# A change to a kernel

A Trainium2 kernel in raw Bass. Each change is traced through the code before it is run; then its result is given, and at the end why.

## The inputs

From the reference program:

~~~python
D_MODEL = 1024
BATCH = 1
SEQ = 1024
DEPTH = 1
DEC_BATCH = 1
DEC_SEQ = 64
PAST_LEN = 256
CHUNK = 64
D_MIX = D_MODEL
HEAD_DIM = 64
N_HEADS = (D_MIX // 2) // HEAD_DIM
N_KV_HEADS = 2
WINDOW = 128
N_PREV_CHUNKS = WINDOW // CHUNK
C_CONV = D_MIX - N_HEADS * HEAD_DIM
CONV_WIDTH = 31
N_GROUPS = 4
EXPERTS_PER_GROUP = 8
N_EXPERTS = N_GROUPS * EXPERTS_PER_GROUP
TOP_K = 2
D_EXPERT = D_MODEL // 2
PLE_DIM = 256
MOE_BLOCK = 128
EPS = 1e-6
Q_W = N_HEADS * HEAD_DIM
KV_W = N_KV_HEADS * HEAD_DIM
D_IN = Q_W + 2 * KV_W + 2 * C_CONV
IN_SPLITS = (Q_W, Q_W + KV_W, Q_W + 2 * KV_W, Q_W + 2 * KV_W + C_CONV)
kernel_name = 'hybrid_swa_conformer_hmoe_stream_step'
~~~

The reference program's inputs, by name, type and shape:

~~~text
x_prompt: float32 [1, 1024, 1024]
x_sample: float32 [1, 64, 1024]
p_prompt: float32 [1, 1, 1024, 256]
p_sample: float32 [1, 1, 64, 256]
cache_k: float32 [1, 1, 128, 2, 64]
cache_v: float32 [1, 1, 128, 2, 64]
state_conv: float32 [1, 1, 30, 512]
g_mix: float32 [1, 1024]
w_in: float32 [1, 1024, 1792]
g_q: float32 [1, 64]
g_k: float32 [1, 64]
sinks: float32 [1, 8]
w_dw: float32 [1, 31, 512]
b_dw: float32 [1, 512]
g_cn: float32 [1, 512]
b_cn: float32 [1, 512]
w_pw: float32 [1, 512, 512]
b_pw: float32 [1, 512]
g_oa: float32 [1, 512]
g_oc: float32 [1, 512]
w_out: float32 [1, 1024, 1024]
g_ffn: float32 [1, 1024]
w_coarse: float32 [1, 1024, 4]
b_coarse: float32 [1, 4]
w_fine: float32 [1, 4, 1024, 8]
b_fine: float32 [1, 4, 8]
w_e_gate: float32 [1, 32, 1024, 512]
w_e_up: float32 [1, 32, 1024, 512]
w_e_down: float32 [1, 32, 512, 1024]
g_ple: float32 [1, 1024]
w_ple_gate: float32 [1, 1024, 1024]
w_ple_proj: float32 [1, 256, 1024]
~~~

## The kernel

This version passes the check below. Parts that the changes do not touch are left out, as marked.

~~~python
from contextlib import ExitStack
import concourse.bass as bass
from concourse import mybir
ALU = mybir.AluOpType
ACT = mybir.ActivationFunctionType
AX = mybir.AxisListType
F32 = mybir.dt.float32
F32R = mybir.dt.float32r
BF16 = mybir.dt.bfloat16
I32 = mybir.dt.int32
P = 128
D = 1024
SEQ, SAMPLE = 1024, 64
TOKENS = SEQ + SAMPLE
NT = SEQ // P + 1
TS = NT - 1
KD = D // P
HD = 64
NH, NKV = 8, 2
QW, KVW = NH * HD, NKV * HD
C = 512
# ... lines 22 to 31 left out
PLE = 256
EPS = 1e-6
NEG = -1e30
CH = 2048
# ... lines 36 to 43 left out
def rows_of(t):
    return P if t < TS else SAMPLE
def build_step(nc, a, o):
    ctx = ExitStack()
    with ctx:
        def sem(name):
            return ctx.enter_context(nc.semaphore(name))
        CONST, B_SIZE = 1524, 8576
        RAW_MOE = 6 * CH
        mem = ctx.enter_context(nc.sbuf_tensor("mem", [P, CONST + NT * D + RAW_MOE + B_SIZE], F32))
# ... lines 54 to 56 left out
        ps = ctx.enter_context(nc.psum_tensor("ps", [P, 8, 512], F32))
# ... lines 58 to 62 left out
        def bank(b, n=512):
            return ps[:, b, 0:n]
        def banks2(b):
            return ps[:, b:b + 2, :].rearrange("p b n -> p (b n)")
        ident = take(P)
# ... lines 68 to 95 left out
        R = take(NT * D).rearrange("p (t n) -> p t n", t=NT)
# ... lines 97 to 101 left out
        S = take(4 * 2 * P)
        qT = take(NH * P)
        pT = take(D)
# ... lines 105 to 112 left out
        raw = [mem[:, A0 + CH * i:A0 + CH * (i + 1)] for i in range(6)]
        B0 = top[0] = A0 + RAW_MOE
        xb = [take(D) for _ in range(2)]
        gmix = take(D)
# ... lines 117 to 128 left out
        top[0] = B0 + 2 * D
        scr = take(2 * C)
        bpw, goc = take(C), take(C)
        gffn = take(D)
        hb = [take(D) for _ in range(2)]
        hT = take(D)
# ... lines 135 to 163 left out
        assert top[0] - NT * EPG >= B0 + 2 * D
        assert top[0] <= B0 + B_SIZE, top[0] - B0
        top[0] = B0
        xs = [take(D) for _ in range(2)]
        th = take(DE)
        y = take(D)
        graw = take(CH)
        wproj = take(CH)
        assert top[0] <= B0 + B_SIZE
        raw += [graw, wproj]
        top[0] = A0
        yb = [[take(D) for _ in range(2)] for _ in range(3)]
        xn3 = [take(D) for _ in range(2)]
        fin = [take(D) for _ in range(2)]
# ... lines 178 to 187 stand in the diff
        s_ld = sem("small_inputs_in")
        s_st = sem("conv_state_in")
# ... lines 190 to 201 left out
        s_xl = sem("x_lo")
        s_z = sem("projected")
# ... lines 204 to 227 left out
        s_zk = sem("last_glu_products")
        s_zero = sem("conv_pads_zero")
# ... lines 230 to 242 stand in the diff
        s_crs = sem("conv_rstd")
        s_cn = sem("conv_normed")
# ... lines 245 to 256 left out
        s_x1 = sem("mixer_residual")
# ... lines 258 to 262 left out
        s_hT = sem("hT_ready")
        s_rl = sem("router_products")
        s_lg = sem("router_logits")
# ... lines 266 to 269 left out
        s_mraw = [sem(f"expert_chunk_in_{c}") for c in range(6)] + [sem("spilled_down_in")] * 2
# ... lines 271 to 290 left out
        s_go = sem("pool_passed")
        g_idx, g_gath, g_use = sem("ovf_indices"), sem("ovf_gathered"), sem("ovf_chunk_used")
# ... lines 293 to 299 stand in the diff
        s_3r = sem("x2_rstd")
        s_3n = sem("x2_normed")
# ... lines 302 to 305 left out
        s_3th = sem("ple_tanh")
        s_3pt = sem("p_transposed")
        s_3pT = sem("pT3_ready")
        s_3p = sem("ple_proj_products")
        s_3m = sem("ple_gated")
# ... lines 311 to 323 left out
        PW0 = KD * GLU0
        glu, qkv_w = ([(w_in[:, 2 * i:2 * i + 2, GLU0:], 2 * i * D) for i in range(4)],
                      [(w_in[:, 2 * i:2 * i + 2, 0:GLU0], 2 * i * GLU0) for i in range(4)])
        mixer_chunks = glu + qkv_w[0:1] + [(w_pw, PW0)] + qkv_w[1:4] + [(w_out[:, 2 * i:2 * i + 2, :], 2 * i * D) for i in range(4)]
# ... lines 328 to 330 left out
        def chunk_buffer(j):
# ... lines 332 to 341 left out
            return raw1[i].rearrange("p (a n) -> p a n", n=D), s_raw[i], 1 if j < 2 else 6 + (j - 9) // 2
# ... lines 343 to 352 left out
        def mixer_hi(eng, j):
# ... lines 354 to 356 left out
            nc.scalar.activation(chunk_view(j, 0), buffer, ACT.Copy).then_inc(s_whi, 1)
        def lo_part(which, out, hi, full):
            return which.tensor_tensor(out, full, hi.bitcast(F32), ALU.subtract)
# ... lines 360 to 364 left out
        def split_product(out, act_hi, act_lo, w_at, first, last):
            nc.tensor.matmul(out, act_hi, whl[:, 0, w_at], start=first, stop=False)
            nc.tensor.matmul(out, act_hi, whl[:, 1, w_at], start=False, stop=False)
            return nc.tensor.matmul(out, act_lo, whl[:, 0, w_at], start=False, stop=last)
# ... lines 369 to 371 left out
            return a["x_prompt"][0, t * P:(t + 1) * P, :] if t < TS else a["x_sample"][0]
        def x_phase(t):
# ... lines 374 to 379 stand in the diff
            with eng.If(count > 2):
                with eng.Fori(1, NOVF - 1) as j:
                    with eng.If(count > j + 1):
                        block_of(j)
        gbuf = [graw, raw[4], raw[5]]
# ... lines 385 to 405 left out
        def _(sp):
            def load_x(n):
                t = n % NT
                if n >= 2:
                    if n < 20:
                        sp.wait_ge(s_xt, 2 * n - 2)
                    else:
                        sp.wait_ge(s_x1, n - 19)
                sp.dma_start(xb[n % 2][0:rows_of(t), :], x_phase(t) if n < NT else x_source(t)).then_inc(s_x[n % 2], 16)
# ... lines 415 to 443 left out
            for row, name in enumerate(("b_dw", "g_cn", "b_cn")):
                sp.dma_start(taps_in[TAPS + row:TAPS + row + 1, :], a[name]).then_inc(s_st, 16)
            sp.dma_start(vb[:, 3, :], a["cache_v"][0, 0].rearrange("t g d -> t (g d)")).then_inc(s_cv, 16)
            for n in range(2, 2 * NT):
# ... lines 448 to 475 left out
                if n == NT + 1:
# ... lines 477 to 483 left out
                    sp.dma_start(o["new_conv_sample"][0, 0], u2[SAMPLE - HALO:SAMPLE, :]).then_inc(s_uos, 16)
# ... lines 485 to 506 left out
            def expert_chunk(e, c):
                w = (gate_v, gate_v, up_v, up_v, down_v, down_v)[c]
                w = w[e] if isinstance(e, int) else w[bass.ds(e, 1)].rearrange("e a b -> (e a) b")
                w = w.rearrange("(p k) n -> p k n", p=P)
# ... lines 511 to 520 stand in the diff
                if t == 0:
                    for c in (0, 1):
                        sp.wait_ge(s_wlv, SPLIT_JOBS - c)
                        sp.dma_start(raw_view(c), expert_chunk(0, c)).then_inc(s_mraw[c], 16)
                sp.wait_ge(s_h, t + 1)
                sp.dma_start(H[t * P:(t + 1) * P], hb[t % 2]).then_inc(s_hst[t % 2], 16)
# ... lines 527 to 532 stand in the diff
            for c in range(4):
                load_expert_chunk(1, c, job(0, c) + 1)
# ... lines 535 to 543 left out
            for c in (4, 5):
                sp.dma_start(raw[c + 2].rearrange("p (k n) -> p k n", k=2), expert_chunk(spilled, c)).then_inc(s_mraw[c + 2], 16)
            w_gate = a["w_ple_gate"][0].rearrange("(k p) n -> p k n", p=P)
# ... lines 547 to 554 stand in the diff
                    sp.wait_ge(g_use, 6 * j + c + 1)
                    sp.dma_start(gbuf[c % 3].rearrange("p (k n) -> p k n", k=4 if c < 4 else 2), expert_chunk(e, c)).then_inc(g_raw[c % 3], 16)
            n_ovf = sp.value_load(novf[0:1, 0:1].bitcast(I32), min_val=0, max_val=NOVF)
# ... lines 558 to 581 stand in the diff
                    sp.wait_ge(s_3f, q + 1)
                    dst = o["y_prompt"][0, q * P:(q + 1) * P] if q < TS else o["y_sample"][0]
# ... lines 584 to 587 left out
        def _(pool):
            last_pow = []
            def rstd(dst, src, scale, signal, count, eps=EPS):
# ... lines 591 to 594 left out
                link(pool, "pool", nc.gpsimd.tensor_scalar(ms[:, 0:n], src, scale, eps, ALU.mult, ALU.add))
                nc.gpsimd.tensor_tensor(dst, ms[:, 0:n], neghalf[:, 0:n], ALU.pow).then_inc(signal, 1)
            link(pool, "pool", nc.gpsimd.memset(ident, 0.0))
            nc.gpsimd.affine_select(out=ident, in_=ident, compare_op=ALU.not_equal, fill=1.0, base=0,
# ... lines 599 to 602 left out
            def x_rstd(n):
                pool.wait_ge(s_ss, n + 1)
                if n < NT:
                    rstd(rsx[:, n:n + 1], ssx[:, n:n + 1], 4.0 / D, s_rs, n + 1, 4.0 * EPS)
                else:
                    rstd(rs2[:, n - NT:n - NT + 1], ss2[:, n - NT:n - NT + 1], 1.0 / D, s_rs, n + 1)
            def sample_taps(first, last):
# ... lines 610 to 618 left out
                if first < TAPS <= last:
                    pool.sem_inc(s_convs, 1)
            def conv_neg_mean(i):
                pool.wait_ge(s_cs, i + 1)
                at = slice(2 * i, min(2 * i + 2, NT))
                nc.gpsimd.tensor_scalar(nmean[:, at], nmean[:, at], -1.0 / C, None, ALU.mult).then_inc(s_cnm, 1)
            def conv_rstd(i):
                at = slice(2 * i, min(2 * i + 2, NT))
# ... lines 627 to 658 left out
            for t in range(NT):
                pool.wait_ge(s_hs, t + 1)
                pool.wait_ge(s_h, t)
                rstd(r1, ss1, 1.0 / D, s_hr, t + 1)
# ... lines 663 to 677 left out
            def gather(b, signal):
                nc.gpsimd.indirect_dma_start(out=xs[b], out_offset=None, in_=H,
                                             in_offset=bass.IndirectOffsetOnAxis(ap=idxg_cur[b].bitcast(I32), axis=0),
                                             bounds_check=TOKENS - 1, oob_is_err=False).then_inc(signal, 16)
            def scatter(b, signal):
                nc.gpsimd.indirect_dma_start(out=Y, out_offset=bass.IndirectOffsetOnAxis(ap=idxs_cur[b].bitcast(I32), axis=0),
                                             in_=y, in_offset=None, bounds_check=2 * TOKENS - 1,
# ... lines 685 to 748 left out
        def _(act):
            def square_sum(src, junk, out, signal):
                nc.scalar.activation(junk, src, ACT.Square, accum_out=out).then_inc(signal, 1)
# ... lines 752 to 759 left out
            def x_hi(n, half, b):
                act.wait_ge(s_xt, 2 * n + half + 1)
                nc.scalar.activation(ahl[:, n % 2, 0, half * C:(half + 1) * C], bank(b), ACT.Copy).then_inc(s_xh, 1)
# ... lines 763 to 770 left out
            for t in range(NT):
# ... lines 772 to 777 left out
                nc.scalar.activation(pT[:, 0:C], bank(3 + 2 * (t % 2)), ACT.Tanh).then_inc(s_th, 1)
                if t == 0:
                    act.wait_ge(s_stt, 1)
                    nc.scalar.activation(uT[:, :, 0:HALO], ps[:, 7, 0:KC * HALO].rearrange("p (c n) -> p c n", c=KC),
                                         ACT.Copy).then_inc(s_stt, 1)
                    nc.scalar.activation(kcache[0:HD, :], ps[0:HD, 7, KC * HALO:KC * HALO + NKV * P], ACT.Copy).then_inc(s_stt, 1)
                    nc.scalar.activation(convw.rearrange("p c j -> p (c j)"), ps[:, 7, TAPS_AT:TAPS_AT + KC * CROWS], ACT.Copy).then_inc(s_stt, 1)
                    nc.scalar.activation(lnh, ps[:, 7, TAPS_AT:TAPS_AT + KC * CROWS].rearrange("p (c j) -> p c j", c=KC)[:, :, TAPS + 1:CROWS],
                                         ACT.Copy, scale=0.5).then_inc(s_stt, 1)
            def phases_in_place(k):
                act.wait_ge(s_Ut, k + 1)
                nc.scalar.activation(U[:, 4 * k:4 * k + 4, BACK:BACK + P], bank(4 + k % 2).rearrange("p (g n) -> p g n", g=4),
                                     ACT.Copy).then_inc(s_U, 1)
# ... lines 791 to 795 left out
            nc.scalar.activation(uT[:, :, HALO:HALO + SAMPLE], bank(6).rearrange("p (c n) -> p c n", c=KC)[:, :, 0:SAMPLE],
                                 ACT.Copy).then_inc(s_uT, 1)
            for j in range(4, J_OUT):
                mixer_hi(act, j)
            def square_qk(t):
# ... lines 801 to 805 left out
                nc.scalar.activation(qkn[:, 0:QW + KVW], banks2(2)[:, 0:QW + KVW], ACT.Square).then_inc(s_sq, 1)
                nc.scalar.activation(vb[:, t % 3, :], banks2(2)[:, QW + KVW:GLU0], ACT.Copy).then_inc(s_v, 1)
            def exps(t, hf):
                act.wait_ge(s_nm, 2 * t + hf + 1)
                lo = P if t == 0 else 0
# ... lines 811 to 815 left out
            def pt_copy(t, hf):
                act.wait_ge(s_pt, 2 * t + hf + 1)
                lo = P if t == 0 else 0
                act_out = pT.rearrange("p (h k) -> p h k", h=4)[:, :, lo:2 * P]
                nc.scalar.activation(act_out, banks2(4).rearrange("p (h k) -> p h k", h=4)[:, :, lo:2 * P], ACT.Copy).then_inc(s_pT, 1)
# ... lines 821 to 826 left out
            def conv_tanh(u):
# ... lines 828 to 830 left out
                if u < 8:
                    c = u % 4
                    nc.scalar.activation(c_t[u % 4], bank(2 + u % 2), ACT.Tanh, bias=lnh[:, c, 1:2], scale=lnh[:, c, 0:1]).then_inc(s_cth, 1)
                else:
                    for c in range(KC):
                        at = slice(c * P, (c + 1) * P)
                        nc.scalar.activation(c_t[0][:, at], bank(0)[:, at], ACT.Tanh, bias=lnh[:, c, 1:2], scale=lnh[:, c, 0:1]).then_inc(s_cth, 1)
            def swish_hi(u):
                act.wait_ge(s_c2, u + 1)
                nc.scalar.activation(swish_at(u)[0], c_t[u % 4], ACT.Copy).then_inc(s_ch, 1)
            square_qk(0)
            for t in range(NT + 1):
# ... lines 843 to 846 left out
                if t < NT:
                    act.wait_ge(s_qkt, t + 1)
                    nc.scalar.activation(qT[0:HD, :], banks2(4)[0:HD, :], ACT.Copy).then_inc(s_qT, 1)
                    src = ps[0:HD, 6, 0:NKV * P].rearrange("p (g k) -> p g k", g=NKV)
                    nc.scalar.activation(kTb[0:HD, t % 2, :, P:2 * P], src, ACT.Copy).then_inc(s_kT, 1)
                    if t < TS - 1:
                        nc.scalar.activation(kTb[0:HD, (t + 1) % 2, :, 0:P], src, ACT.Copy).then_inc(s_kT, 1)
                    if t == TS - 1:
                        nc.scalar.activation(kTb[0:HD, (t + 1) % 2, :, 0:P], kcache[0:HD, :].rearrange("p (g k) -> p g k", g=NKV),
                                             ACT.Copy).then_inc(s_kT, 1)
# ... lines 857 to 873 left out
                if t == TS:
                    act.wait_ge(s_ut, 2)
                    nc.scalar.activation(R[0:SAMPLE, TS, C:2 * C], bank(0)[0:SAMPLE, :], ACT.Copy).then_inc(s_uT, 1)
# ... lines 877 to 883 left out
                if t >= 1:
                    act.wait_ge(s_oe, t)
                    act.wait_ge(s_ors, t - 1)
                    if t == 1:
                        act.wait_ge(s_uos, 16)
# ... lines 889 to 912 left out
            for t in range(NT + 2):
# ... lines 914 to 916 left out
                if t >= 2:
                    if t >= 3:
                        act.wait_ge(s_rl, t - 2)
                    for h in range(2):
                        act.wait_ge(s_ht, 2 * (t - 2) + h + 1)
                        nc.scalar.activation(hT[:, (1 - h) * C:(2 - h) * C], bank(7 - h), ACT.Copy).then_inc(s_hT, 1)
                if t < NT:
                    act.wait_ge(s_x1, t + 1)
# ... lines 925 to 934 stand in the diff
                    act.wait_ge(s_use, used)
                nc.scalar.activation(whl[:, 0, slot * CH:(slot + 1) * CH], raw[c], ACT.Copy).then_inc(s_mhi, jobs)
            def slots_hi(b, count):
                act.wait_ge(s_xst, count)
                nc.scalar.activation(ahl[:, b, 0, :], banks2(0), ACT.Copy).then_inc(s_xsh, 1)
            def gate_tanh(used, turned):
# ... lines 941 to 943 left out
                nc.scalar.activation(th, bank(2), ACT.Tanh, scale=0.5).then_inc(s_mth, 1)
            def hidden_hi(count):
                act.wait_ge(s_mht, count)
                nc.scalar.activation(hhl[:, 0, :], bank(4), ACT.Copy).then_inc(s_hh, 1)
            def out_left(b, used, scattered, indexed):
# ... lines 949 to 953 left out
                    act.wait_ge(s_idx, indexed)
                nc.scalar.activation(y[:, 0:C], bank(5), ACT.Copy, scale=w_cur[b]).then_inc(s_y0, 1)
# ... lines 956 to 961 stand in the diff
            act.wait_ge(s_idx0, 4)
            act.sem_inc(s_idx, 2)
# ... lines 964 to 975 left out
            for i, c in enumerate((4, 5)):
# ... lines 977 to 985 left out
            def ovf_block(j):
                act.wait_ge(g_pe, 2 * j + 1)
                nc.scalar.activation(xs[1], banks2(0), ACT.Copy).then_inc(g_act, 1)
                act.wait_ge(g_use, 6 * j + 5)
                nc.scalar.activation(th, bank(2), ACT.Tanh, scale=0.5).then_inc(g_act, 1)
                act.wait_ge(g_pe, 2 * j + 2)
                nc.scalar.activation(xs[0][:, 0:DE], bank(4), ACT.Copy).then_inc(g_act, 1)
# ... lines 993 to 995 left out
            def x2_square(t):
# ... lines 997 to 999 left out
                square_sum(R[:, t, :], junk_of(th, D), ssx[:, t:t + 1], s_3s)
            def x2_hi(t):
# ... lines 1002 to 1013 stand in the diff
            x2_square(2)
            for t in range(NT):
                if t >= 1:
# ... lines 1017 to 1030 stand in the diff
                link(dve, "dve", ins)
            def dve_chunk(j):
# ... lines 1033 to 1040 left out
            def x_lo(n, half, b):
                dve.wait_ge(s_xh, 2 * n + half + 1)
                at = slice(half * C, (half + 1) * C)
                lo_part(nc.vector, ahl[:, n % 2, 1, at], ahl[:, n % 2, 0, at], bank(b)).then_inc(s_xl, 1)
# ... lines 1045 to 1063 left out
            def conv_out(q):
# ... lines 1065 to 1069 left out
                for i in range(4):
                    g = slice(i * CG, (i + 1) * CG)
# ... lines 1072 to 1085 left out
            chain(nc.vector.tensor_reduce(same, ident.rearrange("p (s c) -> p c s", s=PH), AX.X, ALU.add))
# ... lines 1087 to 1113 left out
            def qk_norm(t):
# ... lines 1115 to 1117 left out
                nc.vector.tensor_tensor(qkn[:, 0:QW + KVW].rearrange("p (h d) -> p h d", d=HD),
                                        banks2(2)[:, 0:QW + KVW].rearrange("p (h d) -> p h d", d=HD),
# ... lines 1120 to 1122 left out
            def biased(t, hf):
                lo = P if t == 0 else 0
# ... lines 1125 to 1127 left out
                hs = slice(4 * hf, 4 * hf + 4)
                s = S.rearrange("p (h k) -> p h k", h=4)[:, :, lo:2 * P]
                nc.vector.scalar_tensor_tensor(s, banks2(6).rearrange("p (h k) -> p h k", h=4)[:, :, lo:2 * P],
                                               HD ** -0.5, bias[:, hs, lo:2 * P], ALU.mult, ALU.add).then_inc(s_sb, 1)
# ... lines 1132 to 1172 left out
            def swish_lo(u):
                dve.wait_ge(s_ch, u + 1)
                hi, lo = swish_at(u)
                lo_part(nc.vector, lo, hi, c_t[u % 4]).then_inc(s_cl, 1)
# ... lines 1177 to 1242 left out
            for t in range(NT + 2):
# ... lines 1244 to 1246 left out
                if t < NT:
                    dve.wait_ge(s_w, t + 1)
                    dve.wait_ge(s_x[t % 2], 16 * ((2 * NT + t) // 2 + 1))
                    nc.vector.tensor_tensor(R[:, t, :], banks2(2 + 2 * (t % 2)), xb[t % 2], ALU.add).then_inc(s_x1, 1)
                if t >= 2:
                    dve.wait_ge(s_rl, t - 1)
                    nc.vector.tensor_tensor(lg[:, t - 2, :], bank(6, NR), rbias, ALU.add).then_inc(s_lg, 1)
                if t < NT:
# ... lines 1255 to 1258 left out
                    dve.wait_ge(s_x1, t + 1)
# ... lines 1260 to 1272 left out
            dve.wait_ge(s_lg, NT)
# ... lines 1274 to 1365 left out
            chain(nc.vector.tensor_scalar(eb[:, 0:NBLK], ids, float(TOKENS), -float(TOKENS), ALU.is_gt, ALU.mult))
            chain(nc.vector.tensor_tensor(tmp48, tmp48, eb[:, 0:NBLK], ALU.add))
            nc.vector.tensor_copy(idx_gather.bitcast(I32), tmp48).then_inc(s_tab, 1)
            def expert_lo(J, slot, c, jobs=1):
                dve.wait_ge(s_mhi, J + 1)
                at = slice(slot * CH, (slot + 1) * CH)
                lo_part(nc.vector, whl[:, 1, at], whl[:, 0, at], raw[c]).then_inc(s_mlv, jobs)
            def slots_lo(b, count):
                dve.wait_ge(s_xsh, count)
                lo_part(nc.vector, ahl[:, b, 1, :], ahl[:, b, 0, :], banks2(0)).then_inc(s_xsl, 1)
# ... lines 1376 to 1422 left out
            def ovf_block(j):
# ... lines 1424 to 1431 left out
                nc.vector.tensor_scalar(y, banks2(5), w_cur[0], None, ALU.mult).then_inc(g_dve, 1)
# ... lines 1433 to 1445 left out
            def x2_lo(t):
                for h in range(2):
                    dve.wait_ge(s_3h, 2 * t + h + 1)
                    at = slice(h * C, (h + 1) * C)
# ... lines 1450 to 1457 stand in the diff
                nc.vector.scalar_tensor_tensor(fin[t % 2], tg[t % 2], 0.5, R[:, t, :], ALU.mult, ALU.add).then_inc(s_3f, 1)
            add_experts(0)
# ... lines 1460 to 1474 left out
        def _(pe):
            def strided_transposes(half, src, b, n):
                for i in range(4):
                    k = 4 * half + i
                    last = nc.tensor.transpose(ps[:, b, i * P:(i + 1) * P], src.rearrange("p (c k) -> p c k", k=n)[:, :, k], ident)
                return last
            def transposes(n, half, src, b, free=None):
                for i in range(4):
                    k = 4 * half + i
                    last = nc.tensor.transpose(ps[:, b, i * P:(i + 1) * P], src[:, k * P:(k + 1) * P], ident)
# ... lines 1485 to 1487 left out
            def x_transpose(n, half, b, src):
                pe.wait_ge(*x_normed(n))
                pe.wait_ge(s_xl, 2 * n + half if n > NT else max(0, 2 * n + half - 1))
                transposes(n, half, src, b).then_inc(s_xt, 1)
# ... lines 1492 to 1494 left out
            for t in range(NT):
# ... lines 1496 to 1504 left out
                for k in range(KD):
                    if t == 0 and k % 2 == 0:
                        weights_ready(pe, k // 2)
                    if k % 4 == 0:
                        pe.wait_ge(s_xl, 2 * t + k // 4 + 1)
                    hi, lo = act_tile(t % 2, k)
                    for n in range(2):
                        last = split_product(bank(zb + n), hi, lo, slice(k * D + n * C, k * D + (n + 1) * C), k == 0, k == KD - 1)
# ... lines 1513 to 1519 left out
                if t == 0:
                    pe.wait_ge(s_st, 16 * 7)
                    for c in range(KC):
                        nc.tensor.transpose(ps[:, 7, c * HALO:(c + 1) * HALO], S[0:HALO, c * P:(c + 1) * P], ident[0:HALO, 0:HALO])
                        nc.tensor.transpose(ps[:, 7, TAPS_AT + c * CROWS:TAPS_AT + (c + 1) * CROWS], taps_in[0:CROWS, c * P:(c + 1) * P],
                                            ident[0:CROWS, 0:CROWS])
                    for g in range(NKV):
                        last = nc.tensor.transpose(ps[0:HD, 7, KC * HALO + g * P:KC * HALO + (g + 1) * P], S[:, C + g * HD:C + (g + 1) * HD], ident)
                    last.then_inc(s_stt, 1)
            def turn_phases(k):
# ... lines 1530 to 1532 left out
                for i in range(4):
                    rows = u_all[:, 4 * k + i, :, :].rearrange("p s c -> p (s c)")
                    last = nc.tensor.transpose(ps[:, 4 + k % 2, i * P:(i + 1) * P], rows, ident)
# ... lines 1536 to 1558 left out
            def qkv(t, half):
# ... lines 1560 to 1566 left out
                pe.wait_ge(s_xl, 2 * n + half + 1)
                for k in range(4 * half, 4 * half + 4):
                    if t == 0 and k % 2 == 0:
                        weights_ready(pe, J_QKV[k // 2])
                    hi, lo = act_tile(n % 2, k)
# ... lines 1572 to 1575 left out
            def score(t, hf):
# ... lines 1577 to 1580 left out
                lo = P if t == 0 else 0
# ... lines 1582 to 1612 left out
            def turn_conv(u):
# ... lines 1614 to 1621 left out
                rows = slice(i * (P // 2), (i + 1) * (P // 2))
                for t in range(TS):
                    out = bank(b).rearrange("p (n s) -> p s n", s=PH)[:, PH - 1 - t, :]
                    last = nc.tensor.transpose(out, R[rows, t, C + c * P:C + (c + 1) * P], ident[rows, rows])
# ... lines 1626 to 1628 left out
            for t in range(NT + 1):
                if t + 1 < NT:
                    x_transpose(NT + t + 1, 0, 0, xb[(NT + t + 1) % 2])
                if t < NT:
# ... lines 1633 to 1639 left out
                    for h in range(NH):
                        nc.tensor.transpose(banks2(4)[0:HD, h * P:(h + 1) * P], qkn[:, h * HD:(h + 1) * HD], ident)
                    for g in range(NKV):
                        last = nc.tensor.transpose(ps[0:HD, 6, g * P:(g + 1) * P], qkn[:, QW + g * HD:QW + (g + 1) * HD], ident)
# ... lines 1644 to 1656 left out
                if t == TS:
                    pe.wait_ge(s_convs, 1)
                    pe.wait_ge(s_xl, 4 * NT)
                    for c in range(KC):
                        last = nc.tensor.transpose(ps[0:SAMPLE, 0, c * P:(c + 1) * P], acc[:, c, :], ident)
# ... lines 1662 to 1681 left out
            for t in range(NT):
# ... lines 1683 to 1685 left out
                for c in range(KC):
                    hi, lo = swish_tile(t, c)
                    last = split_product(bank(4 + t % 2), hi, lo, slice(PW0 + c * C, PW0 + (c + 1) * C), c == 0, c == KC - 1)
# ... lines 1689 to 1694 left out
            for t in range(NT + 2):
                n = 2 * NT + t + 1
                if t + 1 < NT:
                    pe.wait_ge(s_c4, t + 2)
                    for h in range(2):
                        pe.wait_ge(s_xl, 2 * n - 1 + h)
                        transposes(0, h, R[:, t + 1, :], h).then_inc(s_xt, 1)
                if t >= 2:
                    q = t - 2
                    pe.wait_ge(s_h, q + 1)
                    pe.wait_ge(s_hT, 2 * q)
                    transposes(0, 1, hb[q % 2], 7).then_inc(s_ht, 1)
                    pe.wait_ge(s_lg, q)
                    transposes(0, 0, hb[q % 2], 6).then_inc(s_ht, 1)
                if t < NT:
                    zb = 2 + 2 * (t % 2)
                    if t >= 2:
                        pe.wait_ge(s_x1, t - 1)
                    for k in range(KD):
                        if t == 0 and k % 2 == 0:
                            weights_ready(pe, J_OUT + k // 2)
                        if k % 4 == 0:
                            pe.wait_ge(s_xl, 2 * (n - 1) + k // 4 + 1)
                        hi, lo = act_tile((n - 1) % 2, k)
                        for i in range(2):
                            last = split_product(bank(zb + i), hi, lo, slice(k * D + i * C, k * D + (i + 1) * C), k == 0, k == KD - 1)
                    last.then_inc(s_w, 1)
                if t >= 2:
                    pe.wait_ge(s_hT, 2 * q + 2)
# ... lines 1724 to 1729 stand in the diff
            nc.tensor.matmul(bank(0, NE), tri16, A12[:, 0:NE], start=True, stop=True)
            nc.tensor.matmul(ps[:, 0, NE:(NT + 1) * NE], tri16, A12[:, NE:(NT + 1) * NE], start=True, stop=False)
            for t in range(NT - 1, -1, -1):
                later = A12[:, t * NE:(t + 1) * NE].unsqueeze(1).broadcast_to([P, NT - t, NE])
                last = nc.tensor.matmul(ps[:, 0, (t + 1) * NE:(NT + 1) * NE].rearrange("p (t n) -> p t n", n=NE), ones16, later,
# ... lines 1735 to 1740 stand in the diff
                                            start=(k == 0 and t == 0), stop=(k == 1 and t == NT - 1))
                last.then_inc(s_rtp, 1)
            def slots_turned(b, gathered, evacuated):
# ... lines 1744 to 1746 left out
                strided_transposes(0, xs[b], 0, KD)
                strided_transposes(1, xs[b], 1, KD).then_inc(s_xst, 1)
            def expert_product(J, slot, blocks, jobs=1):
                pe.wait_ge(s_mlv, J + 1)
                for i, (b, hi, lo, first, last) in enumerate(blocks):
                    ins = split_product(bank(b), hi, lo, slice(slot * CH + i * C, slot * CH + (i + 1) * C), first, last)
# ... lines 1753 to 1760 left out
            def down(J, slot):
                for c in (0, 1):
                    blocks = []
                    for i in range(4):
                        k = 2 * c + i // 2
                        at = slice(k * P, (k + 1) * P)
                        blocks.append((5 + i % 2, hhl[:, 0, at], hhl[:, 1, at], k == 0, k == KE - 1))
                    expert_product(J + c, slot(c), blocks)
            def hidden_turned(e):
# ... lines 1770 to 1775 stand in the diff
            gate(0, 0, lambda c: c)
            slots_turned(1, 16, 1)
            up(0, 2, lambda c: 2 + c, 3)
# ... lines 1779 to 1797 left out
            def ovf_block(j):
                pe.wait_ge(g_gath, 16 * j + 16)
                strided_transposes(0, xs[0], 0, KD)
                strided_transposes(1, xs[0], 1, KD).then_inc(g_pe, 1)
                pe.wait_ge(g_act, 3 * j + 1)
                for c in range(4):
                    pe.wait_ge(g_raw[c % 3], 32 * j + 16 * (c // 3 + 1))
                    for i in range(4):
                        k = 4 * (c % 2) + i
                        last = nc.tensor.matmul(bank(2 + c // 2), xs[1][:, k * P:(k + 1) * P], gbuf[c % 3][:, i * C:(i + 1) * C],
                                                start=(k == 0), stop=(k == KD - 1))
# ... lines 1809 to 1817 left out
                                                start=(k == 0), stop=(k == KE - 1))
                    last.then_inc(g_use, 1)
# ... lines 1820 to 1869 stand in the diff
_OUTS = [('y_prompt', (1, SEQ, D)), ('y_sample', (1, SAMPLE, D)),
         ('new_k_prompt', (1, 1, P, NKV, HD)), ('new_v_prompt', (1, 1, P, NKV, HD)), ('new_conv_prompt', (1, 1, HALO, C)),
         ('new_k_sample', (1, 1, P, NKV, HD)), ('new_v_sample', (1, 1, P, NKV, HD)), ('new_conv_sample', (1, 1, HALO, C))]
def kernel(**inputs):
# ... lines 1874 to 1879 left out
    for name in _INS:
        arr = _np.ascontiguousarray(inputs[name])
        arrays[f"in_{name}"] = arr
        ins[name] = nc.dram_tensor(f"in_{name}", arr.shape, _mybir.dt.from_np(arr.dtype), kind="ExternalInput").ap()
    for name, shape in _OUTS:
        outs[name] = nc.dram_tensor(f"out_{name}", shape, F32, kind="ExternalOutput").ap()
# ... lines 1886 to 1888 left out
~~~

## The check

Each version is built for the chip and then run in the instruction-level simulator with its race detector on. The run must end, and the outputs must be finite and agree with the reference within bounds. A version can fail by a data race, a semaphore race, a deadlock, NaN or inf, wrong values, a read of memory that it has not written, or a refusal by the build. The simulator fills memory that was never written with NaN and refuses most reads of bytes that still belong to an earlier tile. The race detector takes semaphore waits and drains, with what follows from them, as order. Queue order serves between TensorE's matmuls and transposes, except in the row-tile case below; on another engine it does not order a compute instruction's write after an earlier compute instruction's read, whatever the distance. It also counts as data races, when nothing orders them, two engines on one PSUM bank and 32-partition quadrant, reads included; two matmuls from different row tiles of one tiling mode into one bank and quadrant; and two Pool instructions in which different Q7 cores both read or both write the same 16 partitions, the cores being counted from each operand's start partition. A wait on an engine's compute instruction covers its earlier compute instructions. Most reads of SBUF or PSUM bytes last written under another tensor's name are refused, padding included.

## Change 1, to the kernel above

~~~diff
--- before.py
+++ after.py
@@ -178,10 +178,14 @@
         assert top[0] <= A0 + RAW_MOE
         gple = xs[0]
         tg = [y, graw[:, 0:D]]
-        pT3 = [graw[:, D:D + PLE], graw[:, D + PLE:D + 2 * PLE]]
-        pin = [graw[:, D + 2 * PLE:D + 3 * PLE], graw[:, D + 3 * PLE:D + 4 * PLE]]
+        qb = [wproj[:, i * D:(i + 1) * D] for i in range(2)]
+        w_ple = raw[4]
+        pin = [raw[5][:, i * PLE:(i + 1) * PLE] for i in range(2)]
+        pT3 = [raw[5][:, (2 + i) * PLE:(3 + i) * PLE] for i in range(2)]
+        q_out = raw[5][:, 4 * PLE:4 * PLE + D]
         TD = nc.dram_tensor("taps_by_channel", (C, TAPS), F32).ap()
         H = nc.dram_tensor("h_rows", (TOKENS, D), F32).ap()
+        Q = nc.dram_tensor("ple_rows", (TOKENS, D), F32).ap()
         Y = nc.dram_tensor("y_rows", (2 * TOKENS, D), F32).ap()
         s_id = sem("identity_made")
         s_const = sem("constants_made")
@@ -230,13 +234,13 @@
         s_tapin = sem("taps_out_then_in_place")
         s_ut = sem("sample_glu_then_conv_transposed")
         s_uT = sem("sample_glu_then_conv_in_place")
-        s_uos = sem("sample_conv_state_out")
+        s_uos = sem("sample_conv_state_then_ple_rows_out")
         s_Ut = sem("glu_turned")
         s_U = sem("glu_phases_in_place")
         s_wc = sem("conv_weights_made")
         s_cm = sem("conv_products")
         s_ce = sem("conv_rows")
-        s_convs = sem("sample_conv_done")
+        s_convs = sem("sample_conv_then_ple_row_halves_done")
         s_cs = sem("conv_sums")
         s_cnm = sem("conv_neg_means")
         s_cq = sem("conv_squares")
@@ -293,7 +297,7 @@
         g_raw = [sem(f"ovf_chunk_in_{i}") for i in range(3)]
         g_pe, g_act, g_dve, g_scat = sem("ovf_pe"), sem("ovf_act"), sem("ovf_vector"), sem("ovf_scattered")
         s_y = [sem(f"y_in_{i}") for i in range(3)]
-        s_p = [sem("p_in_0"), sem("p_in_1")]
+        s_p = [sem("p_then_ple_rows_in_0"), sem("p_then_ple_rows_in_1")]
         s_gp = sem("w_ple_proj_in")
         s_x2 = sem("moe_residual")
         s_3s = sem("x2_sum_squares")
@@ -374,6 +378,10 @@
             if t == TS:
                 return a["x_sample"][0]
             return a["x_prompt"][0].rearrange("(p s) d -> s p d", s=PH)[PH - 1 - t]
+        def project_banks(t):
+            return (4, 5) if t % 2 == 0 else (1, 3)
+        def ple_rows_in(t):
+            return 16 * ((5 if t % 2 == 0 else 4) + t // 2 + 1)
         def extra_blocks(eng, count, block_of):
             with eng.If(count > 1):
                 block_of(0)
@@ -511,10 +519,18 @@
                 return w[:, 4 * (c % 2):4 * (c % 2) + 4, :] if c < 4 else w[:, 2 * (c % 2):2 * (c % 2) + 2, :]
             def raw_view(c):
                 return raw[c].rearrange("p (k n) -> p k n", k=4 if c < 4 else 2)
+            def load_p(t):
+                if t >= 2:
+                    sp.wait_ge(s_3pt, t - 1)
+                src = a["p_prompt"][0, 0, t * P:(t + 1) * P] if t < TS else a["p_sample"][0, 0]
+                sp.dma_start(pin[t % 2][0:rows_of(t)], src).then_inc(s_p[t % 2], 16)
             sp.wait_ge(s_cl, 9)
             sp.wait_ge(s_pw, 1)
-            for c in (2, 3, 4, 5):
+            for c in (2, 3):
                 sp.dma_start(raw_view(c), expert_chunk(0, c)).then_inc(s_mraw[c], 16)
+            sp.dma_start(w_ple.rearrange("p (k n) -> p k n", k=2), a["w_ple_proj"][0].rearrange("(k p) n -> p k n", p=P)).then_inc(s_gp, 16)
+            load_p(0)
+            load_p(1)
             for n in range(2 * NT + 2, 3 * NT):
                 load_x(n)
                 t = n - 2 * NT - 2
@@ -527,6 +543,16 @@
             for t in (NT - 2, NT - 1):
                 sp.wait_ge(s_h, t + 1)
                 sp.dma_start(H[t * P:t * P + rows_of(t)], hb[t % 2][0:rows_of(t)]).then_inc(s_hst[t % 2], 16)
+            for t in range(NT):
+                if t + 2 < NT:
+                    load_p(t + 2)
+                r = rows_of(t)
+                sp.wait_ge(s_convs, 1 + 2 * t + 2)
+                sp.dma_start(Q[t * P:t * P + r], q_out[0:r]).then_inc(s_uos, 16)
+            sp.wait_ge(s_3p, NT)
+            sp.dma_start(raw_view(4), expert_chunk(0, 4)).then_inc(s_mraw[4], 16)
+            sp.wait_ge(s_uos, 16 + 16 * NT)
+            sp.dma_start(raw_view(5), expert_chunk(0, 5)).then_inc(s_mraw[5], 16)
             def load_expert_chunk(e, c, lo_before):
                 sp.wait_ge(s_mlv, lo_before)
                 sp.dma_start(raw_view(c), expert_chunk(e, c)).then_inc(s_mraw[c], 16)
@@ -547,8 +573,14 @@
             for c in range(4):
                 sp.wait_ge(s_mlv, job(NE, c) + 1)
                 sp.dma_start(raw[c].rearrange("p (k n) -> p k n", k=2), w_gate[:, 2 * c:2 * c + 2, :]).then_inc(s_mraw[c], 16)
+            def load_projected(t):
+                r = rows_of(t)
+                if t >= 2:
+                    sp.wait_ge(s_3m, t - 1)
+                sp.dma_start(qb[t % 2][0:r], Q[t * P:t * P + r]).then_inc(s_p[t % 2], 16)
             sp.wait_ge(s_mlv, J_PLE)
-            sp.dma_start(wproj.rearrange("p (k n) -> p k n", k=2), a["w_ple_proj"][0].rearrange("(k p) n -> p k n", p=P)).then_inc(s_gp, 16)
+            load_projected(0)
+            load_projected(1)
             def ovf_block(j):
                 e = sp.value_load((ebk[0:1, j + 1:j + 2] if isinstance(j, int) else ebk[0:1, bass.ds(j + 1, 1)]).bitcast(I32), min_val=0, max_val=NE - 1)
                 for c in range(6):
@@ -558,24 +590,17 @@
             extra_blocks(sp, n_ovf, ovf_block)
             sp.wait_ge(s_moe, 1)
             sp.wait_ge(s_mlv, J_PLE + 4)
-            def load_p(t):
-                if t >= 2:
-                    sp.wait_ge(s_3pt, t - 1)
-                src = a["p_prompt"][0, 0, t * P:(t + 1) * P] if t < TS else a["p_sample"][0, 0]
-                sp.dma_start(pin[t % 2][0:rows_of(t)], src).then_inc(s_p[t % 2], 16)
             for t in range(NT + 3):
                 if t < NT:
                     r = rows_of(t)
                     if t >= 3:
                         sp.wait_ge(s_x2, t - 2)
-                    if t == 0:
-                        load_p(0)
                     for k in range(2):
                         sp.dma_start(yb[t % 3][k][0:r], Y[k * TOKENS + t * P:k * TOKENS + t * P + r]).then_inc(s_y[t % 3], 16)
                     if t == 0:
                         sp.dma_start(gple, a["g_ple"][0].partition_broadcast(P)).then_inc(s_gm, 16)
-                    else:
-                        load_p(t)
+                if 3 <= t <= NT:
+                    load_projected(t - 1)
                 if t >= 3:
                     q = t - 3
                     r = rows_of(q)
@@ -925,10 +950,23 @@
                     if t >= 1:
                         act.wait_ge(s_hr, t)
                     square_sum(R[:, t, :], junk_of(scr[:, P:2 * C], D), ss1, s_hs)
+            def p_turned(t):
+                act.wait_ge(s_3pt, t + 1)
+                nc.scalar.activation(pT3[t % 2], bank(7 - t % 2, PLE), ACT.Copy).then_inc(s_3pT, 1)
+            def projected(t):
+                act.wait_ge(s_3p, t + 1)
+                act.wait_ge(s_uos, 16 + 16 * t)
+                for i, b in enumerate(project_banks(t)):
+                    nc.scalar.activation(q_out[:, i * C:(i + 1) * C], bank(b), ACT.Copy).then_inc(s_convs, 1)
             act.wait_ge(s_rta, 1)
             nc.scalar.activation(eqc, dc, ACT.Exp).then_inc(s_rta, 1)
+            p_turned(0)
+            p_turned(1)
+            projected(0)
             act.wait_ge(s_rta, 3)
             nc.scalar.activation(e2, mt, ACT.Exp).then_inc(s_rta, 1)
+            p_turned(2)
+            projected(1)
             def expert_hi(J, slot, c, arrived, used, jobs=1):
                 act.wait_ge(s_mraw[c], arrived)
                 if used is not None:
@@ -956,6 +994,12 @@
             act.wait_ge(s_w, NT)
             for c in range(4):
                 expert_hi(c, c, c, 16, None, 3 if c == 3 else 1)
+                p_turned(c + 3)
+                projected(c + 2)
+            for t in (6, 7, 8):
+                if t + 1 < NT:
+                    p_turned(t + 1)
+                projected(t)
             slots_hi(0, 1)
             slots_hi(1, 2)
             gate_tanh(2, None)
@@ -1002,12 +1046,6 @@
                 for h in range(2):
                     act.wait_ge(s_3t, 2 * t + h + 1)
                     nc.scalar.activation(ahl[:, t % 2, 0, h * C:(h + 1) * C], bank(h), ACT.Copy).then_inc(s_3h, 1)
-                if t >= 1:
-                    p_turned(t)
-            def p_turned(t):
-                act.wait_ge(s_3pt, t + 1)
-                nc.scalar.activation(pT3[t % 2], bank(6, PLE), ACT.Copy).then_inc(s_3pT, 1)
-            p_turned(0)
             x2_square(0)
             x2_hi(0)
             x2_square(1)
@@ -1017,14 +1055,14 @@
                     act.wait_ge(s_3g, t)
                     if t >= 3:
                         act.wait_ge(s_3f, t - 2)
-                    nc.scalar.activation(tg[(t - 1) % 2], banks2(2), ACT.Tanh, scale=0.5).then_inc(s_3th, 1)
+                    nc.scalar.activation(tg[(t - 1) % 2], banks2(2 + 2 * ((t - 1) % 2)), ACT.Tanh, scale=0.5).then_inc(s_3th, 1)
                 if t + 1 < NT:
                     x2_hi(t + 1)
                 if t + 3 < NT:
                     x2_square(t + 3)
             act.wait_ge(s_3g, NT)
             act.wait_ge(s_3f, NT - 2)
-            nc.scalar.activation(tg[(NT - 1) % 2], banks2(2), ACT.Tanh, scale=0.5).then_inc(s_3th, 1)
+            nc.scalar.activation(tg[(NT - 1) % 2], banks2(2 + 2 * ((NT - 1) % 2)), ACT.Tanh, scale=0.5).then_inc(s_3th, 1)
         @block.vector
         def _(dve):
             def chain(ins):
@@ -1450,8 +1488,8 @@
                     lo_part(nc.vector, ahl[:, t % 2, 1, at], ahl[:, t % 2, 0, at], bank(h)).then_inc(s_3l, 1)
             def add_ple(t):
                 dve.wait_ge(s_3th, t + 1)
-                dve.wait_ge(s_3p, t + 1)
-                nc.vector.scalar_tensor_tensor(tg[t % 2], tg[t % 2], 1.0, banks2(4), ALU.add, ALU.mult).then_inc(s_3m, 1)
+                dve.wait_ge(s_p[t % 2], ple_rows_in(t))
+                nc.vector.scalar_tensor_tensor(tg[t % 2], tg[t % 2], 1.0, qb[t % 2], ALU.add, ALU.mult).then_inc(s_3m, 1)
                 dve.wait_ge(s_3m, t + 1)
                 if t >= 2:
                     dve.wait_ge(s_out[t % 2], 16 * (t // 2))
@@ -1724,6 +1762,32 @@
                     for k in range(KD):
                         last = nc.tensor.matmul(bank(6, NR), hT[:, k * P:(k + 1) * P], wr[:, k, :], start=(k == 0), stop=(k == KD - 1))
                     last.then_inc(s_rl, 1)
+            def p_transpose(t):
+                pe.wait_ge(s_p[t % 2], 16 * (t // 2 + 1))
+                pe.wait_ge(s_3pT, max(0, t - 1))
+                for k in range(PLE // P):
+                    last = nc.tensor.transpose(ps[:, 7 - t % 2, k * P:(k + 1) * P], pin[t % 2][:, k * P:(k + 1) * P], ident)
+                last.then_inc(s_3pt, 1)
+            def ple_project(t):
+                if t == 0:
+                    pe.wait_ge(s_gp, 16)
+                pe.wait_ge(s_3pT, t + 1)
+                if t >= 2:
+                    pe.wait_ge(s_convs, 1 + 2 * (t - 1))
+                for k in range(PLE // P):
+                    for i, b in enumerate(project_banks(t)):
+                        last = nc.tensor.matmul(bank(b), pT3[t % 2][:, k * P:(k + 1) * P], w_ple[:, k * D + i * C:k * D + (i + 1) * C],
+                                                start=(k == 0), stop=(k == PLE // P - 1))
+                last.then_inc(s_3p, 1)
+            pe.wait_ge(s_hT, 2 * NT)
+            pe.wait_ge(s_lg, NT)
+            pe.wait_ge(s_x1, NT)
+            pe.wait_ge(s_xl, 6 * NT)
+            p_transpose(0)
+            p_transpose(1)
+            for t in range(2):
+                ple_project(t)
+                p_transpose(t + 2)
             pe.wait_ge(s_ld, 16 * LOADS)
             pe.wait_ge(s_rt, 1)
             pe.wait_ge(s_const, 6)
@@ -1735,6 +1799,9 @@
                                         start=False, stop=(t == 0), skip_group_check=(t > 0))
             last.then_inc(s_rtp, 1)
             for k in range(2):
+                for t in range(2, 6) if k == 0 else range(6, 7):
+                    ple_project(t)
+                    p_transpose(t + 2)
                 pe.wait_ge(s_rt, 2 + k)
                 for t in range(NT):
                     last = nc.tensor.matmul(bank(2, 2 * NBLK), Ph[:, t * P:(t + 1) * P], V[:, t * 2 * NBLK:(t + 1) * 2 * NBLK],
@@ -1770,6 +1837,8 @@
                 pe.wait_ge(s_mh, e + 1)
                 pe.wait_ge(s_hl, e + 1)
                 strided_transposes(0, th, 4, KE).then_inc(s_mht, 1)
+            for t in range(7, NT):
+                ple_project(t)
             pe.wait_ge(s_tab, 1)
             slots_turned(0, 16, None)
             pe.wait_ge(s_xsl, 1)
@@ -1820,50 +1889,30 @@
             n_ovf = pe.value_load(novf[0:1, 0:1].bitcast(I32), min_val=0, max_val=NOVF)
             pe.sem_inc(g_use, 3)
             extra_blocks(pe, n_ovf, ovf_block)
-            def p_transpose(t):
-                pe.wait_ge(s_p[t % 2], 16 * (t // 2 + 1))
-                pe.wait_ge(s_3pT, t)
-                for k in range(PLE // P):
-                    last = nc.tensor.transpose(ps[:, 6, k * P:(k + 1) * P], pin[t % 2][:, k * P:(k + 1) * P], ident)
-                last.then_inc(s_3pt, 1)
             def x2_transpose(t):
                 pe.wait_ge(s_3n, t + 1)
                 for h in range(2):
                     if t >= 1:
                         pe.wait_ge(s_3l, 2 * t + h - 1)
                     transposes(0, h, xn3[t % 2], h).then_inc(s_3t, 1)
-            def ple_project(t):
-                pe.wait_ge(s_3pT, t + 1)
-                pe.wait_ge(s_3m, t)
-                for k in range(PLE // P):
-                    for i in range(2):
-                        last = nc.tensor.matmul(bank(4 + i), pT3[t % 2][:, k * P:(k + 1) * P], wproj[:, k * D + i * C:k * D + (i + 1) * C],
-                                                start=(k == 0), stop=(k == PLE // P - 1))
-                last.then_inc(s_3p, 1)
             pe.wait_ge(s_moe, 1)
-            pe.wait_ge(s_gp, 16)
-            p_transpose(0)
-            ple_project(0)
             x2_transpose(0)
             for t in range(NT):
                 if 1 <= t < NT - 1:
                     x2_transpose(t + 1)
-                    p_transpose(t + 1)
-                pe.wait_ge(s_3th, t)
+                if t >= 2:
+                    pe.wait_ge(s_3th, t - 1)
                 for k in range(KD):
                     if t == 0 and k == KD // 2:
                         x2_transpose(1)
-                        p_transpose(1)
                     if t == 0 and k % 2 == 0:
                         pe.wait_ge(s_mlv, J_PLE + k // 2 + 1)
                     if k % 4 == 0:
                         pe.wait_ge(s_3l, 2 * t + k // 4 + 1)
                     hi, lo = act_tile(t % 2, k)
                     for i in range(2):
-                        last = split_product(bank(2 + i), hi, lo, slice(k * D + i * C, k * D + (i + 1) * C), k == 0, k == KD - 1)
+                        last = split_product(bank(2 + 2 * (t % 2) + i), hi, lo, slice(k * D + i * C, k * D + (i + 1) * C), k == 0, k == KD - 1)
                 last.then_inc(s_3g, 1)
-                if t >= 1:
-                    ple_project(t)
 _INS = ['x_prompt', 'x_sample', 'p_prompt', 'p_sample', 'cache_k', 'cache_v', 'state_conv', 'g_mix', 'w_in', 'g_q', 'g_k',
         'sinks', 'w_dw', 'b_dw', 'g_cn', 'b_cn', 'w_pw', 'b_pw', 'g_oa', 'g_oc', 'w_out', 'g_ffn', 'w_coarse', 'b_coarse',
         'w_fine', 'b_fine', 'w_e_gate', 'w_e_up', 'w_e_down', 'g_ple', 'w_ple_gate', 'w_ple_proj']
~~~

### Trace

1. Hunks in order.
- Buffers: `qb` is the two halves of `wproj`; `w_ple = raw[4]`; `pin`, `pT3` and `q_out` lie in `raw[5]`; there is a new DRAM tensor `Q`.
- `s_uos`, `s_convs` and `s_p` get second lives. The helpers are `project_banks` (4,5 even; 1,3 odd) and `ple_rows_in`.
- SP: `load_p` moves early; chunks 4 and 5 of expert 0 load after the PLE projection; rows are stored to `Q` and later reloaded by `load_projected`.
- ACT: `p_turned` and `projected` are interleaved with router and expert 0 work; the tanh source alternates banks 2,3 and 4,5.
- DVE: `add_ple` reads `qb` instead of PSUM.
- PE: transposes go to banks 7 and 6, and projections run around the rank products. The tail drops both and alternates gate banks.

2. Layout. `raw[5]` holds 2048 columns: `pin` takes 0..511, `pT3` 512..1023, `q_out` 1024..2047, which is an exact fit. `w_ple` uses 2*1024 = 2048 columns. `qb` uses 2*1024 of `wproj`. All stay inside their buffers.

3. `pin` and `pT3` reuse. `load_p(2)` waits `s_3pt` 1, so transpose 0 has read `pin[0]`. `p_turned(2)` overwrites `pT3[0]` after `s_3pt` 3. PE issues `ple_project(0)` before `p_transpose(2)`, and the Trainium skill's TensorE page says matmuls start and complete in program order. The same holds at t=8: project 6 precedes transpose 8. This is closed.

4. First bank use. Before the first transpose PE waits `s_hT` 18, `s_lg` 9, `s_x1` 9, `s_xl` 54. These cover banks 7 and 6 (hT copies and router logits), banks 2 to 5 (residual sums), and banks 0 and 1 (the last split of mixer activations, n=26 gives 2*26+2 = 54). Banks 1, 3, 4, 5, 6 and 7 are free.

5. Transpose bank reuse. `p_transpose(t)` waits `s_3pT >= t-1`: t=2 waits 1, t=8 waits 7. Each value means the copy of tile t-2 is finished, and that tile used the same bank. This holds.

6. Projection bank reuse inside the sequence. `ple_project(2)` waits `s_convs >= 3`: one from Pool and two from `projected(0)`. Project 7 waits 13, hence `projected(5)`; project 8 waits 15, hence `projected(6)`. Within the nine projections every bank pair is drained before it is rewritten. No project waits for 17 (`projected(7)`) or 19 (`projected(8)`).

7. Can the engines wait in a ring? PE's projects 0 and 1 and transposes 2 and 3 need only `s_3pT` 1 and 2, which ACT gives after `s_rta` 1. The rank products then run. ACT passes `s_rta` 3, then `p_turned(2)` and `projected(1)`. In the chunk loop, c=0 needs transpose 3 and project 2; c=3 needs transpose 6 and project 5. PE issues all of those before the `s_rt` 2 wait. Then `p_turned(7)` needs transpose 7 (still in k=0), and `p_turned(8)` needs transpose 8 in k=1. Chunks 0 to 3 were issued by SP before its Q loop. No ring is visible.

8. `q_out` and `Q`. `projected(t)` waits `s_uos >= 16+16*t`: 16 for t=0 from the old conv-state store, 144 for t=8 after eight row stores. SP waits `s_convs` 3, 5, ..., 19 before each store, so both halves are in. The final wait `16+16*9 = 160` precedes the chunk 5 load into `raw[5]`, and `s_3p` 9 precedes the chunk 4 load over `w_ple`. Stores have landed before any reload.

9. Second lives of semaphores. `s_p[0]` receives p loads 0,2,4,6,8, five in all; projected row 0 makes 96, equal to `16*(5+0+1)`. `s_p[1]` receives four; row tile 1 makes 80. `s_convs` value 1 is consumed by PE in its conv phase, before ACT's later increments. `s_uos` value 16 is consumed by ACT at t=1. No wait is met by a foreign increment.

10. Final phase. Gate products of tile t use banks 2,3 or 4,5 and wait `s_3th >= t-1`, so tanh t-2 is done. `load_projected(2)` waits `s_3m` 1 before rewriting `qb[0]`. DVE reads `qb[t%2]` from SBUF, a legal operand. For t=8, rows 64..127 of `qb[0]` keep tile 6's finite values and are not stored. That part holds.

11. Handover from projection to MoE. Does anything drain the last projections before PE reuses their banks? The printed order on PE is:
`for t in range(7, NT): ple_project(t)`
`pe.wait_ge(s_tab, 1)`
`slots_turned(0, 16, None)`
The last call does `strided_transposes(0, xs[b], 0, KD)` into bank 0 and `strided_transposes(1, xs[b], 1, KD)` into bank 1. Tile 7 is odd, so its halves sit in banks 1 and 3. ACT reads bank 1 in `projected(7)`, only after `s_3p` 8 and `s_uos` 128, the latter being a DMA completion.

12. Candidate orders for that pair. Project 8 uses banks 4 and 5 and waits `s_convs` 15, which stops at `projected(6)`, and `s_3pT` 9, which ACT raises in `p_turned(8)` just before `projected(7)`. `s_tab` comes from DVE's table arithmetic, fed by PE's `s_rtp` and not by ACT's projected copies. The `evacuated` argument is None. DVE's `expert_lo` for expert 0 rests on `s_mhi`, raised before `projected(5)`. ACT's next signal after `projected(8)` is `slots_hi(0, 1)`, which itself waits for these transposes. The gather takes `H` rows, whose stores SP issues before the Q loop. The waits inside `slots_turned` and around Pool's gather are left out, but they are unchanged lines and cannot name the new `s_convs` counts; an accidental route through a later SP transfer is the remaining possibility.

13. The other leftover banks. Bank 3 (tile 7) and banks 4,5 (tile 8) are next written by up, hidden and down products. Those follow `s_xsl`, fed by `slots_hi` on ACT, which is issued after `projected(8)`; ACT is strict FIFO and a wait on its instruction covers earlier ones. Only bank 1 is exposed.

14. Weighing. The buffers, counts and stores agree. The exposed access is PE's transposes of the first gathered block into bank 1 against ACT's copy of projection 7 from it. That is a write after a read with no ordering visible, in all four quadrants. The detector judges by order rather than timing, so it should report this whenever no hidden route exists. The forecast is a data race on PSUM bank 1.

Verdict before the run: it fails with a data race (chance of passing: 21 in 100).

### Result

The version failed with a data race.

~~~text
PsumBankConflict: PSUM bank conflict (core 0): PE WRITE(ps) and the earlier Activation READ(ps) both use PSUM bank 1, partitions 0-31, and nothing orders them: the earlier instruction is Activation instruction #365 and engine PE is only synchronized with Activation instructions through #364.
Prior Instruction I-2013 : ACT Activation wait:S[sample_conv_state_then_ple_rows_out]>=128 out=[dt.float32@mem_set+22004:[[31604, 128], [1, 512]]] in=[dt.float32@ps_set+512:[[4096, 128], [1, 512]], 0, 1, 0] func=ActivationFunctionType.Copy  update:S[sample_conv_then_ple_row_halves_done]++1
Current Instruction I-6977 :  PE Matmult out=[dt.float32@ps_set+512:[[4096, 128], [1, 128]]] in=[dt.float32@mem_set:[[31604, 128], [1, 128]], dt.float32@mem_set+23032:[[31604, 128], [8, 128]]] start_tensor_calc=True stop_tensor_calc=True is_transpose=True tile_size=(128, 128) tile_position=(0, 0) 
~~~

## Trying a fix

Steps 11, 12 and 14 found it: Activation #365 is `projected(7)`'s bank 1 copy, waiting 128; PE's I-6977 is `slots_turned(0, 16, None)`, synchronized only through #364, `p_turned(8)`. PE needs `s_convs` at 1 + 2*9 = 19, which also covers banks 3, 4 and 5.

~~~diff
--- before.py
+++ after.py
@@ -1840,4 +1840,5 @@
             for t in range(7, NT):
                 ple_project(t)
+            pe.wait_ge(s_convs, 1 + 2 * NT)
             pe.wait_ge(s_tab, 1)
             slots_turned(0, 16, None)
~~~

The wait covers both copies of `projected(8)` and, with them, every earlier ACT read of a projection bank, before any transpose of gathered rows. It should not close a ring: ACT needs only `s_3p` 9 and `s_uos` 144, and SP's row 7 store needs `s_convs` 17, all reachable from work already issued. The count ends at exactly 19. What remains is a second fault hidden by the early stop, in the spilled-chunk or final phase. Chance of passing: 84 in 100.

The patched version passed the check.

The run confirms that the added wait removes the race without a deadlock; the patched version was not run on a chip. It cures the fault but adds more order than needed. "PE needs `s_convs` at 1 + 2*9 = 19" is false: 1 + 2·7 + 1 = 16 covers the bank 1 read. Given up is any overlap of the block's transposes with tile 7's copy of bank 3 and tile 8's copies. The smaller wait was not run, and it rests on step 13 for banks 3, 4 and 5.

## Why change 1 failed

The rule that decides the case is the check's: two engines on one PSUM bank and quadrant must be ordered, reads included. Before the change the PLE products ran after `s_moe` in banks 4 and 5, so no such copy read bank 1 here. The Trainium skill's PSUM page says overlapping accesses raise `PSUM_COLLISION` and mostly spoil reads. A chip would be exposed whenever its timing let the two meet or let PE write first (not run).

The trace in hindsight. The forecast was right, and by the right cause. Steps 11 and 12 decided it.

Step 7 is false in "need only `s_3pT` 1 and 2". `ple_project(0)` also waits for `s_gp` 16, and transposes 2 and 3 wait for 32 on `s_p[0]` and `s_p[1]`.

Step 12 is false in "DVE's `expert_lo` for expert 0 rests on `s_mhi`, raised before `projected(5)`" for chunks 4 and 5. SP loads chunk 4 only after `s_3p` 9 and chunk 5 only after `s_uos` 160, so ACT can split them only after `projected(5)`. The sentence holds for chunks 0 to 3.

Step 12 rested on left-out lines in `slots_turned` and around the gather; the message settles that they give no hidden order. The passing run of the patched version supports the no-deadlock finding of step 7 and the counts of steps 8 to 10. It does not test step 13's finding that bank 3 and banks 4 and 5 need no further wait, because the wait for 19 covers those copies as well.

To carry over. When a pipelined side job is moved in front of another phase on the same PSUM banks, check the last tiles: the loop's own waits for bank reuse stop short of them, so the next phase's first write to each bank must be ordered after that bank's last evacuation, by its own wait or by one that already implies it.
